# A change to a kernel

A Trainium2 kernel in raw Bass. Each change is traced through the code before it is run; then its result is given, and at the end why.

## The inputs

From the reference program:

~~~python
D_MODEL = 1024
BATCH = 1
SEQ = 128
DEPTH = 1
DEC_BATCH = 1
DEC_SEQ = 1024
PAST_LEN = 128
GRID_W = 64
D_FOURIER = 512
N_FOURIER_GROUPS = 8
FOURIER_GROUP = D_FOURIER // N_FOURIER_GROUPS
D_RWKV = D_MODEL - D_FOURIER
HEAD_SIZE = 64
N_RWKV_HEADS = D_RWKV // HEAD_SIZE
DECAY_LORA = 64
ICLR_LORA = 64
GATE_LORA = 128
D_RWKV_IN = 3 * D_RWKV + 2 * DECAY_LORA + 2 * ICLR_LORA + GATE_LORA
D_IN = D_FOURIER + D_RWKV_IN
D_FF = 2816
N_MOD = 9
RMS_EPS = 1e-6
GN_EPS = 64e-5
kernel_name = 'hybrid_fnet_rwkv7_diffusion_step'
_drawn_inputs = setup_inputs
def setup_inputs(seed: int = 0) -> dict:
    key = jax.random.key(seed)
    ks = jax.random.split(key, 32)
    f32 = jnp.float32
    def nrm(k, shape, s):
        return jax.random.normal(k, shape, f32) * s
    def unif(k, shape, lo, hi):
        return jax.random.uniform(k, shape, f32, lo, hi)
    L = DEPTH
    st_shape = (DEC_BATCH, DEPTH, N_RWKV_HEADS, HEAD_SIZE, HEAD_SIZE)
    return {
        'x_prompt': nrm(ks[0], (BATCH, SEQ, D_MODEL), 1.0),
        'x_sample': nrm(ks[1], (DEC_BATCH, DEC_SEQ, D_MODEL), 1.0),
        'state_fwd': nrm(ks[2], st_shape, 0.5),
        'state_bwd': nrm(ks[3], st_shape, 0.5),
        'c': nrm(ks[4], (DEC_BATCH, D_MODEL), 1.0),
        'c_ctx': nrm(ks[5], (D_MODEL,), 1.0),
        'w_mod': nrm(ks[6], (L, D_MODEL, N_MOD * D_MODEL), 0.5 * D_MODEL ** -0.5),
        'b_mod': nrm(ks[7], (L, N_MOD * D_MODEL), 0.02),
        'norm_g': 1.0 + nrm(ks[8], (L, 3, D_MODEL), 0.05),
        'ffn_w_gate': nrm(ks[9], (L, 2, D_MODEL, D_FF), D_MODEL ** -0.5),
        'ffn_w_up': nrm(ks[10], (L, 2, D_MODEL, D_FF), D_MODEL ** -0.5),
        'ffn_w_down': nrm(ks[11], (L, 2, D_FF, D_MODEL), D_FF ** -0.5),
        'w_in': nrm(ks[12], (L, D_MODEL, D_IN), D_MODEL ** -0.5),
        'shift_mu': unif(ks[13], (L, D_RWKV_IN), 0.2, 0.8),
        'decay_w0': unif(ks[14], (L, 2, D_RWKV), -6.0, -1.0),
        'decay_w2': nrm(ks[15], (L, 2, DECAY_LORA, D_RWKV), 0.5 * DECAY_LORA ** -0.5),
        'iclr_a0': nrm(ks[16], (L, 2, D_RWKV), 0.1),
        'iclr_a2': nrm(ks[17], (L, 2, ICLR_LORA, D_RWKV), 0.5 * ICLR_LORA ** -0.5),
        'gate_g2': nrm(ks[18], (L, GATE_LORA, D_RWKV), GATE_LORA ** -0.5),
        'k_k': 0.85 + nrm(ks[19], (L, D_RWKV), 0.05),
        'k_a': 1.0 + nrm(ks[20], (L, D_RWKV), 0.05),
        'r_k': nrm(ks[21], (L, D_RWKV), 0.1),
        'ln_x_w': 1.0 + nrm(ks[22], (L, D_RWKV), 0.05),
        'ln_x_b': nrm(ks[23], (L, D_RWKV), 0.02),
        'w_out': nrm(ks[24], (L, D_MODEL, D_MODEL), D_MODEL ** -0.5),
        'final_norm': 1.0 + nrm(ks[25], (D_MODEL,), 0.05),
    }
def setup_inputs(seed=0):
    import zlib
    import numpy as np
    out = dict(_drawn_inputs(seed))
    spreads = {}
    factors = {'state_fwd': 8.0, 'state_bwd': 8.0, 'ln_x_w': 8.0, 'ln_x_b': 34.479}
    for name, (base, spread) in spreads.items():
        noise = np.random.default_rng([zlib.crc32(name.encode()), seed]).standard_normal(out[name].shape)
        drawn = base * np.exp(spread * noise) if base else spread * noise
        out[name] = jnp.asarray(drawn.astype(out[name].dtype))
    for name, factor in factors.items():
        out[name] = (out[name] * factor).astype(out[name].dtype)
    return out
~~~

## The kernel

This version passes the check below. Parts that the changes do not touch are left out, as marked.

~~~python
from contextlib import ExitStack
from itertools import count
import numpy as np
import concourse.bass as bass
from concourse import mybir
ALU = mybir.AluOpType
ACT = mybir.ActivationFunctionType
F32 = mybir.dt.float32
F32R = mybir.dt.float32r
BF16 = mybir.dt.bfloat16
P = 128
D = 1024
KD = D // P
TS = 1024
TP = 128
T = TS + TP
NT = T // P
NC = 3
CW = T // NC
# ... lines 20 to 22 left out
GROUPS = FF // P // 2
# ... lines 24 to 31 left out
RMS_EPS = 1e-6
# ... lines 33 to 38 left out
C_ID, C_MASK, C_ONE, C_BLK, C_CLS = 0, 128, 384, 512, 640
# ... lines 40 to 61 left out
class Steps:
    def __init__(self, sem, names):
        self.sem, self.names, self.n = sem, list(names), 0
        self.count = {name: i + 1 for i, name in enumerate(self.names)}
        assert len(self.count) == len(self.names)
    def did(self, name, ins):
        assert self.names[self.n] == name, (self.names[self.n], name)
        self.n += 1
        ins.then_inc(self.sem, 1)
    def wait(self, eng, name):
        eng.wait_ge(self.sem, self.count[name])
class Stage:
    def __init__(self, nc):
        self.nc, self.sems, self.ctx = nc, [], ExitStack()
    def sem(self, name):
        s = self.ctx.enter_context(self.nc.semaphore(name))
        self.sems.append(s)
        return s
# ... lines 80 to 99 left out
        lo, hi = max(a, c * CW), min(b, (c + 1) * CW)
# ... lines 101 to 109 left out
        pe_t = Steps(pe_s, ["prm", "bias"] + [f"x{n}" for n in range(2 * NT)])
        dve_t = Steps(dve_s, ["prm", "bias"] + [f"x{n}" for n in range(0, 2 * NT, 2)])
        act_t = Steps(act_s, [f"x{n}" for n in range(1, 2 * NT, 2)])
        rows = [(io["c"], "c"), (io["c_ctx"].rearrange("(a n) -> a n", a=1), "c_ctx"),
                (io["norm_g"].rearrange("l i n -> (l i) n"), "norm_g"),
                (io["final_norm"].rearrange("(a n) -> a n", a=1), "final_norm"), (io["shift_mu"], "shift_mu"),
                (io["decay_w0"].rearrange("l i n -> (l i) n"), "w0"), (io["iclr_a0"].rearrange("l i n -> (l i) n"), "a0"),
                (io["k_k"], "k_k"), (io["k_a"], "k_a"), (io["r_k"], "r_k"), (io["ln_x_w"], "ln_w"), (io["ln_x_b"], "ln_b")]
# ... lines 118 to 167 left out
def mod_stage(nc, io, sb):
    SLOTS = 3
    with Stage(nc) as st, nc.psum_tensor("md_ps", [P, 4, 512], F32) as ps, \
# ... lines 171 to 173 left out
        c_zero, c_ready, summed, copied = st.sem("c_zero"), st.sem("c_ready"), st.sem("summed"), st.sem("copied")
        turned, quad_copied, own, done = st.sem("turned"), st.sem("quad_copied"), st.sem("own"), st.sem("done")
        wsrc = io["w_mod"].rearrange("l (k p) n -> p (l k) n", p=P)
        with st.block() as block:
# ... lines 178 to 190 left out
            def _(act):
                act.wait_ge(c_zero, 1)
                for s, name in enumerate(("c", "c_ctx")):
                    at, n = PRM[name]
# ... lines 195 to 215 left out
            def _(dve):
# ... lines 217 to 241 left out
                at, n = PRM["norm_g"]
                steps.did("sc", dve.tensor_scalar(mv[:, :, 1, :], mv[:, :, 1, :], 1.0, None, ALU.add))
                steps.wait(dve, "sc")
                for i in range(3):
                    m = mod[:, (3 * i + 1) * KD:(3 * i + 2) * KD, :]
                    last = dve.tensor_tensor(m, m, sb["prm"][:, at + i * KD:at + (i + 1) * KD].unsqueeze(2)
                                             .to_broadcast([P, KD, 2]), ALU.mult)
                steps.did("g", last)
# ... lines 250 to 269 stand in the diff
            return self.sb["prm"][:, at:at + 1]
        return self.sb["mod"][:, (3 * self.i + 1) * KD + k, s:s + 1]
    def shift(self, k, s):
# ... lines 273 to 339 stand in the diff
                                                                     rstd, ALU.mult, ALU.mult))
                continue
# ... lines 342 to 355 stand in the diff
    x = sb["x"]
    with Stage(nc) as st, nc.psum_tensor(f"ff_ps{f}", [P, 8, 512], F32) as ps, \
            nc.sbuf_tensor(f"ff_raw{f}", [P, RAW, D], F32) as raw, nc.sbuf_tensor(f"ff_whi{f}", [P, UNITS, D], F32R) as w_hi, \
            nc.sbuf_tensor(f"ff_wlo{f}", [P, UNITS, D], F32R) as w_lo, \
            nc.sbuf_tensor(f"ff_s{f}", [P, 4, CW], F32) as buf, nc.sbuf_tensor(f"ff_n{f}", [P, 2, T], F32) as tmp, \
            nc.sbuf_tensor(f"ff_uhi{f}", [P, 2, T], F32R) as hid_hi, nc.sbuf_tensor(f"ff_ulo{f}", [P, 2, T], F32R) as hid_lo, \
# ... lines 362 to 368 stand in the diff
        gate_free, up_free, down_free = st.sem("gate_free"), st.sem("up_free"), st.sem("down_free")
        hid_hi_s, hid_lo_s = st.sem("hid_hi_s"), st.sem("hid_lo_s")
        TILES, DOWNS = 2 * NC, NC * KD
        def unit_src(g, u):
            if u in (D0, D1):
                return io["ffn_w_down"][0, f, bass.ds((g * 2 + (u - D0)) * P, P), :]
# ... lines 375 to 379 left out
        with st.block() as block:
            @block.sync
            def _(sp):
                for u in range(RAW):
                    sp.dma_start(unit_dst(raw, u, u), unit_src(0, u)).then_inc(raw_in[u], 16)
                def rest(g):
                    for u in range(RAW, UNITS):
                        sp.wait_ge(w_lo_s, g * UNITS + (u - RAW + 1))
                        sp.dma_start(unit_dst(raw, u, u % RAW), unit_src(g, u)).then_inc(raw_in[u % RAW], 16)
                with sp.Fori(0, GROUPS - 1) as g:
                    rest(g)
                    for u in range(RAW):
                        sp.wait_ge(w_lo_s, g * UNITS + (u + RAW + 1))
                        sp.dma_start(unit_dst(raw, u, u), unit_src(g + 1, u)).then_inc(raw_in[u], 16)
# ... lines 394 to 404 stand in the diff
                            if c == 0:
                                pe.wait_ge(w_lo_s, g * UNITS + (u + 1))
                            pe.wait_ge(free, g * TILES + (t + 1))
                            for k in range(KD):
                                ks = slice(k * P, (k + 1) * P)
                                last = mm3(pe, ps[:, base + t % 2, 0:CW], w_hi[:, u, ks], w_lo[:, u, ks],
                                           h_hi[:, k, cols], h_lo[:, k, cols], k == 0, k == KD - 1)
                            last.then_inc(done, 1)
                    for n in range(DOWNS):
                        c, o = n // KD, n % KD
                        if n == 0:
                            pe.wait_ge(w_lo_s, g * UNITS + UNITS)
                        if o == 0:
                            pe.wait_ge(hid_lo_s, g * TILES + (NC + c + 1))
                        pe.wait_ge(down_free, g * DOWNS + (n + 1))
                        for m in range(2):
                            os = slice(o * P, (o + 1) * P)
                            cols = slice(c * CW, (c + 1) * CW)
# ... lines 423 to 432 stand in the diff
                def split(g, u):
                    act.wait_ge(raw_in[u % RAW], (g * 2 + (u // RAW + 1)) * 16)
                    act.activation(w_hi[:, u, :], raw[:, u % RAW, :], ACT.Copy).then_inc(w_hi_s, 1)
                def hidden(g, t):
                    act.wait_ge(gate_done, g * TILES + (t + 1))
                    act.wait_ge(up_free, g * TILES + (t + 1))
                    act.activation(silu[:, t % 2, :], ps[:, t % 2, 0:CW], ACT.Silu).then_inc(gate_free, 1)
                    m, c = t // NC, t % NC
                    act.wait_ge(up_free, g * TILES + (t + 3))
# ... lines 442 to 466 stand in the diff
            @block.vector
            def _(dve):
                dve.sem_inc(up_free, 2)
                def split(g, u):
                    dve.wait_ge(w_hi_s, g * UNITS + (u + 1))
                    dve.tensor_tensor(w_lo[:, u, :], raw[:, u % RAW, :], w_hi[:, u, :].bitcast(F32), ALU.subtract)\
                       .then_inc(w_lo_s, 1)
                def hidden(g, t):
                    m, c = t // NC, t % NC
                    dve.wait_ge(gate_free, g * TILES + (t + 3))
                    dve.wait_ge(up_done, g * TILES + (t + 1))
                    dve.tensor_tensor(hid[:, t % 2, :], ps[:, 2 + t % 2, 0:CW], silu[:, t % 2, :], ALU.mult)\
                       .then_inc(up_free, 1)
                    dve.wait_ge(hid_hi_s, g * TILES + (t + 1))
                    dve.tensor_tensor(hid_lo[:, m, c * CW:(c + 1) * CW], hid[:, t % 2, :],
                                      hid_hi[:, m, c * CW:(c + 1) * CW].bitcast(F32), ALU.subtract).then_inc(hid_lo_s, 1)
                def update(g, n):
                    c, o = n // KD, n % KD
                    dve.wait_ge(down_done, g * DOWNS + (n + 1))
                    for s, a, b in parts(c):
                        xs = x[:, o, c * CW + a:c * CW + b]
                        last = dve.scalar_tensor_tensor(xs, ps[:, 4 + n % 4, a:b],
                                                        sb["mod"][:, (3 * (2 * f) + 2) * KD + o, s:s + 1], xs,
# ... lines 490 to 516 stand in the diff
def project_stage(nc, io, sb, h_hi, h_lo, zd, u):
    RAW = 2
    with Stage(nc) as st, nc.psum_tensor("pj_ps", [P, 8, 512], F32) as ps, \
            nc.sbuf_tensor("pj_raw", [P, RAW, D], F32) as raw, nc.sbuf_tensor("pj_whi", [P, 2, D], F32R) as w_hi, \
# ... lines 521 to 527 stand in the diff
        z_copied, shifted, own, mu_s, z_free = st.sem("z_copied"), st.sem("shifted"), st.sem("own"), st.sem("mu_s"), st.sem("z_free")
        wsrc = io["w_in"][0].rearrange("(k p) n -> p k n", p=P)
        NU = NP
        PAIRS, LAST = NZ // 2, NZ - 1
        ADDS = 6
        TILES = NZ + NU
# ... lines 534 to 537 left out
        with st.block() as block:
            @block.sync
            def _(sp):
# ... lines 541 to 554 left out
                for n in range(2 * AHEAD, NZ):
                    store(n, n % 2)
                    if n + 4 < TILES:
                        sp.wait_ge(w_lo_s, n + 3)
                        load(sp, n + 4, n % 2)
                sp.wait_ge(z_out[0], 16 * (PAIRS + 1))
# ... lines 561 to 571 stand in the diff
                            ks = slice(k * P, (k + 1) * P)
# ... lines 573 to 580 stand in the diff
                    tile(n, n % 2)
            @block.scalar
            def _(act):
                act.sem_inc(chunk_free, 2 * NC)
                def z_tile(i, b):
                    act.wait_ge(z_free, i + 1)
                    for c in range(NC):
                        act.wait_ge(chunk_done, i * NC + (c + 1))
                        act.activation(z[:, b, c * CW:(c + 1) * CW], ps[:, 4 * b + c, 0:CW], ACT.Copy).then_inc(chunk_free, 1)
# ... lines 590 to 601 stand in the diff
                        upper(i * 2 + b + 2, b, (i + 2) * 16)
                for n in range(2 * PAIRS, TILES):
# ... lines 604 to 613 left out
            def _(dve):
                dve.sem_inc(z_free, 2)
                at, _n = PRM["shift_mu"]
# ... lines 617 to 625 left out
                def lower(i, b):
                    dve.wait_ge(w_hi_s, i + 1)
                    dve.tensor_tensor(w_lo[:, b, :], raw[:, b, :], w_hi[:, b, :].bitcast(F32), ALU.subtract).then_inc(w_lo_s, 1)
                def z_tile(i, b, stored):
# ... lines 630 to 641 left out
                    for n, (dst, src, j) in enumerate(adds):
                        dve.wait_ge(own, i * ADDS + (n + 1))
                        ins = dve.scalar_tensor_tensor(dst, src, m[:, j:j + 1], dst, ALU.mult, ALU.add)
                        if n < ADDS - 1:
                            ins.then_inc(own, 1)
                        else:
# ... lines 648 to 659 stand in the diff
                with dve.Fori(1, PAIRS) as i:
                    for b in range(2):
                        z_tile(i * 2 + b, b, i * 16)
                        lower(i * 2 + (b + 2), b)
                z_tile(LAST, LAST % 2, 16 * PAIRS)
                for n in range(2 * PAIRS + 2, TILES):
                    lower(n, n % 2)
def fourier_stage(nc, io, sb, u, md):
    H = TS // 2
    HT = H // P
    with Stage(nc) as st, nc.psum_tensor("fo_ps", [P, 8, 512], F32) as ps, \
            nc.sbuf_tensor("fo_f", [P, 2, 256], F32) as feat, nc.sbuf_tensor("fo_eo", [P, 2, NP, H], F32) as eo, \
            nc.sbuf_tensor("fo_t", [P, HT, 2, NP, P], F32) as f, nc.sbuf_tensor("fo_fp", [P, NP, 256], F32) as fp, \
# ... lines 673 to 679 left out
        pe_t = Steps(st.sem("pe_s"), ["p0", "p1", "h"] + TOK + ["prompt", "mid"] + [f"{n}{j}" for j in range(NP) for n in "SC"])
        dve_t = Steps(st.sem("dve_s"), ["zero", "first", "e", "o"] + [n for n in TOK if n[0] == "e"] + ["mid"] +
                      [f"{n}{j}" for j in range(NP) for n in ("plus", "minus")])
        act_t = Steps(st.sem("act_s"), ["p0", "p1", "h"] + [n for n in TOK if n[0] == "o"] + ["prompt"] +
                      [f"S{j}" for j in range(NP)])
        with st.block() as block:
# ... lines 686 to 698 left out
            def _(pe):
# ... lines 700 to 708 left out
                for n, name in enumerate(TOK):
                    a, t = n // HT, n % HT
                    bank = (3 + n) % 8
# ... lines 712 to 748 left out
                dve_t.did("first", dve.tensor_copy(eo[:, 0, :, 0:1], u[:, :, 0:1]))
# ... lines 750 to 796 left out
        act_t = Steps(st.sem("act_s"), [f"m{k}" for k in range(KD)] + [f"w{o}" for o in range(KD)])
        dve_t = Steps(st.sem("dve_s"), [f"m{k}" for k in range(KD)] + ["w0", "w1"] +
                      [n for o in range(KD) for n in [f"x{o}_{c}" for c in range(NC)] + [f"w{o + 2}"] * (o + 2 < KD)])
        pe_t = Steps(st.sem("pe_s"), [f"o{o}_{c}" for o in range(KD) for c in range(NC)])
# ... lines 801 to 845 left out
                def lower(o):
                    act_t.wait(dve, f"w{o}")
                    dve_t.did(f"w{o}", dve.tensor_tensor(w_lo[:, o % 2, :], raw[:, o % 2, :],
                                                         w_hi[:, o % 2, :].bitcast(F32), ALU.subtract))
# ... lines 850 to 862 left out
    def __init__(self, nc, ctx):
        def sbuf(name, shape, dt=F32):
            return ctx.enter_context(nc.sbuf_tensor("rw_" + name, shape, dt))
        self.lora = sbuf("lora", [P, 3, T])
        self.reset = sbuf("reset", [P, T], BF16)
        self.w2, self.a2, self.g2 = sbuf("w2", [P, P]), sbuf("a2", [P, P]), sbuf("g2", [P, P])
        self.pp = sbuf("pp", [P, 10])
        self.pn = sbuf("pn", [P, 10])
        self.kk = sbuf("kk", [P, T])
        self.sq = sbuf("sq", [P, T])
        self.bonus = sbuf("bonus", [P, T])
        self.inv = sbuf("inv", [P, 2 * NT])
        self.rkv = sbuf("rkv", [P, 3, T])
        self.ar = sbuf("ar", [P, 2, 2, T])
        self.bk = sbuf("bk", [P, 2, NCH, 2, HS])
        self.gr = sbuf("gr", [P, 2, 2, NCH, 2 * HS])
        self.bt = sbuf("bt", [P, 2, NCH, P])
        self.sv = sbuf("sv", [P, 2, 2, NCH, HS])
        wt = sbuf("wt", [P, 2, 2, NCH, HS])
        self.wt = wt[0:HS]
        self.work = sbuf("work", [P, 6144])
        self.pc = sbuf("pc", [P, 2, NCH])
        self.m = sbuf("m", [P, 2, 2, HS])
        self.mp = sbuf("mp", [P, 2, HS])
        self.m0 = sbuf("m0", [P, 2, HS])
        self.st = sbuf("st", [P, 2, HS])
        w = wt[:, :, :, :, :].rearrange("p d h c n -> p (d h c n)")
        g = self.gr[:, :, :, :, :].rearrange("p d h c n -> p (d h c n)")
        self.sw, self.ai = [[w[:, n * T:(n + 1) * T] for n in (m, m + 1)] for m in (0, 2)]
        self.e1, self.e2 = [[g[:, n * T:(n + 1) * T] for n in (m, m + 1)] for m in (0, 2)]
# ... lines 893 to 898 left out
        last = pe.matmul(ps[:, 2 * t:2 * t + 2], x[:, t * P:(t + 1) * P], sb["cst"][:, C_BLK:C_BLK + P:HS],
                         start=True, stop=True)
# ... lines 901 to 903 left out
        last = pe.matmul(ps[:, t * P:(t + 1) * P], wide[:, (c * NC + t) * P:(c * NC + t + 1) * P],
                         sb["cst"][:, C_ID:C_ID + P], start=True, stop=True)
# ... lines 906 to 928 left out
    def __init__(self, st, io, sb, rw, zd, p, ps):
        self.io, self.sb, self.rw, self.zd, self.p, self.ps = io, sb, rw, zd, p, ps
        self.z_in, self.w_in = [st.sem(f"z_in{n}") for n in range(3)], [st.sem(f"w_in{n}") for n in range(2)]
        self.pe_t = Steps(st.sem("prep_pe"), self.ITEMS)
        self.act_t = Steps(st.sem("prep_act"), ["kraw", "sq"] + [x for i in range(NCH) for x in self.act_names(i)])
        self.dve_t = Steps(st.sem("prep_dve"), ["pn", "ka1"] + [x for i in range(NCH) for x in self.dve_names(i)])
# ... lines 935 to 944 left out
        return (self.act_t if name[0] in "wa" else self.dve_t)
# ... lines 946 to 948 left out
        rw, cols = self.rw, bass.ds(self.p * P, P)
# ... lines 950 to 952 left out
        for dst, name, sem in ((rw.w2, "decay_w2", self.w_in[0]), (rw.a2, "iclr_a2", self.w_in[1])):
            sp.dma_start(dst[:, :], self.io[name][0].rearrange("d i n -> (d i) n")[:, cols]).then_inc(sem, 16)
    def pe(self, pe, i):
        rw = self.rw
        for name in self.items(i):
            n = self.ITEMS.index(name)
            if n >= 2:
                before = self.ITEMS[n - 2]
                self.of(before).wait(pe, before)
            bank = self.ps[:, n % 2, :]
            if name == "ss":
                self.act_t.wait(pe, "sq")
                last = head_sums(pe, self.sb, bank, rw.sq[:, :])
            else:
                c = int(name[-1])
                if name[0] in "wa":
                    d, which = int(name[1]), "wa".index(name[0])
                    rows = slice(HS * d, HS * d + HS)
                    pe.wait_ge(self.w_in[which], 16)
                    last = pe.matmul(bank[:, 0:CW], (rw.w2, rw.a2)[which][rows, :], rw.lora[rows, which, c * CW:(c + 1) * CW],
                                     start=True, stop=True)
                else:
                    self.dve_t.wait(pe, "wide")
                    last = spread(pe, self.sb, bank, rw.sq[:, :], c)
            self.pe_t.did(name, last)
# ... lines 978 to 1066 left out
        act_t = Steps(st.sem("act_s"), ["P0", "iP0", "P1", "iP1", "Pp0", "Pp1"])
        dve_t = Steps(st.sem("dve_s"), ["pp"] + [f"{n}{d}" for d in range(2) for n in ("pc", "R", "Lp", "B", "K")] +
                      ["A0", "A1", "bonus"])
# ... lines 1070 to 1118 left out
        pe_t = Steps(st.sem("pe_s"), [x for n in range(2 * NG) for x in ([f"g{n}", f"b{n}"] + [f"v{n}"] * (n < NG))] + ["m0"])
        dve_t = Steps(st.sem("dve_s"), [f"g{n}" for n in range(2 * NG)] + ["m0"])
        act_t = Steps(st.sem("act_s"), [x for n in range(2 * NG) for x in ([f"b{n}"] + [f"v{n}"] * (n < NG))])
# ... lines 1122 to 1194 left out
        tmp = work[0:2 * U, 0:2048].rearrange("p (b i j) -> p b i j", b=2, i=B)
# ... lines 1196 to 1282 left out
        at = rw.bk[0:HS, :, :, :, :].rearrange("p d c b n -> p d c (b n)")
        NB = 2 * U // 8
        pe_t = Steps(st.sem("pe_s"), ["f0", "f1", "w0", "w1"] + [f"z{n}" for n in range(NB)] + [f"u{n}" for n in range(NB)] +
                     [f"a{n}" for n in range(6)])
        dve_t = Steps(st.sem("dve_s"), ["f0", "w0"] + [f"z{n}" for n in range(0, NB, 2)] + [f"u{n}" for n in range(0, NB, 2)] +
                      [f"a{n}" for n in range(0, 6, 2)])
        act_t = Steps(st.sem("act_s"), ["f1", "w1"] + [f"z{n}" for n in range(1, NB, 2)] + [f"u{n}" for n in range(1, NB, 2)] +
                      [f"a{n}" for n in range(1, 6, 2)])
        both = lambda n: dve_t if n % 2 == 0 else act_t
        first = lambda d: slice(0, B) if d == 0 else slice(B, HS)
# ... lines 1293 to 1382 left out
        pe_t = Steps(st.sem("pe_s"), [x for i in range(NCH) for x in (f"S{i}_0", f"S{i}_1", f"M{i}_0", f"Y{i}_0", f"M{i}_1", f"Y{i}_1")] +
                     ["st0", "st1"])
        dve_t = Steps(st.sem("dve_s"), ["zero"] + [x for i in range(NCH) for x in
                                                   [f"S{i}_0", f"S{i}_1"] + [f"M{i}_0", f"M{i}_1"]])
        act_t = Steps(st.sem("act_s"), [f"Y{i}_{d}" for i, d in SD] + ["st0", "st1"])
# ... lines 1388 to 1491 left out
def rw_finish(nc, sb, rw, md, p):
    y, yb, wide, c2 = (rw.work[:, n * T:(n + 1) * T] for n in range(4))
    b3 = lambda t: t.rearrange("p (c n) -> p c n", c=NC)
    pp = lambda n: rw.pp[:, PP[n]:PP[n] + 1]
    inv = rw.mp[:, 0, 0:2 * NT]
    with Stage(nc) as st, nc.psum_tensor(fresh("p_ps"), [P, 8, 512], F32) as ps:
        lo, hi = ps[:, 0:3, 0:CW], ps[:, 3:6, 0:CW]
        pe_t = Steps(st.sem("pe_s"), ["mean", "gate", "var", "rstd"])
# ... lines 1500 to 1565 left out
def mixer(nc, io, sb, zd, md):
    with nc.sbuf_tensor("mx_u", [P, NP, T], F32) as u:
        with nc.sbuf_tensor("h1_hi", [P, KD, T], F32R) as h_hi, nc.sbuf_tensor("h1_lo", [P, KD, T], F32R) as h_lo:
            project_stage(nc, io, sb, h_hi, h_lo, zd, u)
        fourier_stage(nc, io, sb, u, md)
# ... lines 1571 to 1610 stand in the diff
                    sp.wait_ge(copied[0], t + 1)
                    sp.wait_ge(copied[1], t + 1)
                    dst = io["y_sample"][0, t * P:(t + 1) * P, :] if t * P < TS else io["y_prompt"][0, :, :]
                    sp.dma_start(dst, rows[:, t % 4, :]).then_inc(stored[t % 4], 16)
                for n in range(4):
                    sp.wait_ge(stored[n], 16 * len(range(n, NT, 4)))
def program(nc, io, upto=99):
    with ExitStack() as ctx:
        def keep(name, shape, dt=F32):
            return ctx.enter_context(nc.sbuf_tensor(name, shape, dt))
# ... lines 1621 to 1625 left out
        with nc.sbuf_tensor("x", [P, KD, T], F32) as x:
# ... lines 1627 to 1629 left out
            with nc.sbuf_tensor("h0_hi", [P, KD, T], F32R) as h_hi, nc.sbuf_tensor("h0_lo", [P, KD, T], F32R) as h_lo:
# ... lines 1631 to 1634 left out
        with nc.sbuf_tensor("x_again", [P, KD, T], F32) as x:
# ... lines 1636 to 1638 left out
            if upto >= 3:
                with nc.sbuf_tensor("h2_hi", [P, KD, T], F32R) as h_hi, nc.sbuf_tensor("h2_lo", [P, KD, T], F32R) as h_lo:
# ... lines 1641 to 1659 left out
~~~

## The check

Each version is built for the chip and then run in the instruction-level simulator with its race detector on. The run must end, and the outputs must be finite and agree with the reference within bounds. A version can fail by a data race, a semaphore race, a deadlock, NaN or inf, wrong values, a read of memory that it has not written, or a refusal by the build. The simulator fills memory that was never written with NaN and refuses most reads of bytes that still belong to an earlier tile.

## Change 1, to the kernel above

~~~diff
--- before.py
+++ after.py
@@ -250,20 +250,34 @@
                 steps.did("h0", dve.tensor_scalar(mv[:, 0, 2, :], mv[:, 0, 2, :], 0.5, None, ALU.mult))
                 steps.did("h2", dve.tensor_scalar(mv[:, 2, 2, :], mv[:, 2, 2, :], 0.5, None, ALU.mult))
 class Norm:
-    def __init__(self, st, sb, i, h_hi, h_lo, tmp, inv, ps, banks):
-        self.sb, self.i, self.h_hi, self.h_lo, self.tmp, self.inv, self.ps, self.banks = \
-            sb, i, h_hi, h_lo, tmp, inv, ps, banks
-        ck = [(c, k) for c in range(NC) for k in range(KD)]
+    def __init__(self, st, sb, i, h_hi, h_lo, tmp, inv, ps, stats, banks):
+        self.sb, self.i, self.h_hi, self.h_lo, self.inv, self.ps, self.stats, self.banks = \
+            sb, i, h_hi, h_lo, inv, ps, stats, banks
+        self.sq, self.nrm, self.acc = tmp
         self.final = h_lo is None
-        self.pe_t = Steps(st.sem("norm_pe"), ["sum"] + [f"wide{c}" for c in range(NC)])
-        self.act_t = Steps(st.sem("norm_act"), [f"sq{k}" for k in range(KD)] + ["sqrt"] +
-                           [f"hi{c}_{k}" for c, k in ck if not self.final])
-        names = []
-        for c in range(NC):
-            names += [x for k in range(KD) for x in ([f"n{c}_{k}"] + ([f"lo{c}_{k - 1}"] if k else []))]
-            names += [f"lo{c}_{KD - 1}"]
-        self.dve_t = Steps(st.sem("norm_dve"), [f"acc{k}" for k in range(1, KD)] + ["ms", "inv", "wide"] +
-                           [n for n in names if n[0] == "n" or not self.final])
+        self.pe_t = Steps(st.sem("norm_pe"), [f"{n}{c}" for c in range(NC) for n in ("sum", "wide")])
+        self.act_t = Steps(st.sem("norm_act"), [
+            *self.names("sq", 0, 0, KD), *self.names("sq", 1, 0, KD // 2), "sqrt0", *self.names("sq", 1, KD // 2, KD),
+            *self.hi(0, 0, 3), "sqrt1", *self.hi(0, 3, KD),
+            *[x for k in range(4) for x in (*self.names("sq", 2, 2 * k, 2 * k + 2), *self.hi(1, k, k + 1))],
+            *self.hi(1, 4, 6), "sqrt2", *self.hi(1, 6, KD), *self.hi(2, 0, KD)])
+        self.dve_t = Steps(st.sem("norm_dve"), [
+            *self.names("acc", 0, 1, KD), *self.names("acc", 1, 1, KD // 2), "ms0", *self.names("acc", 1, KD // 2, KD),
+            "inv0", "wide0", *self.chunk(0, 0, 2), "ms1", *self.chunk(0, 2, 4), "inv1", *self.chunk(0, 4, 5), "wide1",
+            *self.chunk(0, 5, KD + 1),
+            *[x for k in range(4) for x in (*self.names("acc", 2, max(1, 2 * k), 2 * k + 2), *self.chunk(1, k, k + 1))],
+            *self.chunk(1, 4, 6), "ms2", *self.chunk(1, 6, 7), "inv2", *self.chunk(1, 7, 8), "wide2",
+            *self.chunk(1, 8, KD + 1), *self.chunk(2, 0, KD + 1)])
+    @staticmethod
+    def names(name, c, first, last):
+        return [f"{name}{c}_{k}" for k in range(first, last)]
+    def hi(self, c, first, last):
+        return [] if self.final else self.names("hi", c, first, last)
+    def chunk(self, c, first, last):
+        out = []
+        for k in range(first, last):
+            out += [f"n{c}_{k}"] * (k < KD) + [f"lo{c}_{k - 1}"] * (k > 0 and not self.final)
+        return out
     def scale(self, k, s):
         if self.final:
             at = PRM["final_norm"][0] + k
@@ -273,67 +287,105 @@
         return self.sb["mod"][:, 3 * self.i * KD + k, s:s + 1]
     def ready(self, eng, c):
         self.dve_t.wait(eng, f"n{c}_{KD - 1}" if self.final else f"lo{c}_{KD - 1}")
-    def temp(self, c, k):
+    def temp(self, t, c, k):
         n = (c * KD + k) % 3
-        return self.tmp[1][:, n * CW:(n + 1) * CW]
-    def bank(self, c):
-        return self.banks[(c + 1) % len(self.banks)]
-    def pe(self, pe):
-        self.dve_t.wait(pe, f"acc{KD - 1}")
-        for t in range(NT):
-            last = pe.matmul(self.ps[:, self.banks[0], t:t + 1], self.tmp[2][:, t * P:(t + 1) * P],
-                             self.sb["cst"][:, C_ONE:C_ONE + 1], start=True, stop=True)
-        self.pe_t.did("sum", last)
-        self.dve_t.wait(pe, "wide")
-        for c in range(NC):
-            if c >= len(self.banks):
-                self.dve_t.wait(pe, f"n{c - len(self.banks)}_{KD - 1}")
+        return t[:, n * CW:(n + 1) * CW]
+    def pe(self, pe, c):
+        for c in ((0, 1), (2, ), ())[c]:
+            self.dve_t.wait(pe, f"acc{c}_{KD - 1}")
+            for t in range(NC):
+                last = pe.matmul(self.ps[:, self.stats, c * NC + t:c * NC + t + 1],
+                                 self.acc[:, (c * NC + t) * P:(c * NC + t + 1) * P],
+                                 self.sb["cst"][:, C_ONE:C_ONE + 1], start=True, stop=True)
+            self.pe_t.did(f"sum{c}", last)
+            self.dve_t.wait(pe, f"wide{c}")
             for t in range(NC):
                 at = (c * NC + t) * P
-                last = pe.matmul(self.ps[:, self.bank(c), t * P:(t + 1) * P], self.tmp[0][:, at:at + P],
+                last = pe.matmul(self.ps[:, self.banks[c], t * P:(t + 1) * P], self.acc[:, at:at + P],
                                  self.sb["cst"][:, C_ID:C_ID + P], start=True, stop=True)
             self.pe_t.did(f"wide{c}", last)
-    def act_squares(self, act):
-        for k in range(KD):
-            if k >= 2:
-                self.dve_t.wait(act, f"acc{max(k - 2, 1)}")
-            self.act_t.did(f"sq{k}", act.activation(self.tmp[k % 2], self.sb["x"][:, k, :], ACT.Square))
-    def act_sqrt(self, act):
-        self.dve_t.wait(act, "ms")
-        self.act_t.did("sqrt", act.activation(self.inv[:, :], self.inv[:, :], ACT.Sqrt))
+    def act_squares(self, act, c, first, last):
+        for k in range(first, last):
+            if c or k >= 3:
+                n, kk = divmod(c * KD + k - 3, KD)
+                self.dve_t.wait(act, f"acc{n}_{max(kk, 1)}")
+            self.act_t.did(f"sq{c}_{k}", act.activation(self.temp(self.sq, c, k), self.sb["x"][:, k, c * CW:(c + 1) * CW],
+                                                        ACT.Square))
+    def act_sqrt(self, act, c):
+        self.dve_t.wait(act, f"ms{c}")
+        inv = self.inv[:, c * NC:(c + 1) * NC]
+        self.act_t.did(f"sqrt{c}", act.activation(inv, inv, ACT.Sqrt))
+    def act_head(self, act):
+        self.act_squares(act, 0, 0, KD)
+        self.act_squares(act, 1, 0, KD // 2)
+        self.act_sqrt(act, 0)
+        self.act_squares(act, 1, KD // 2, KD)
     def act_chunk(self, act, c):
         for k in range(KD):
+            if c == 0 and k == 3:
+                self.act_sqrt(act, 1)
+            if c == 1 and k < 4:
+                self.act_squares(act, 2, 2 * k, 2 * k + 2)
+            if c == 1 and k == 6:
+                self.act_sqrt(act, 2)
+            if self.final:
+                continue
             self.dve_t.wait(act, f"n{c}_{k}")
             for s, a, b in parts(c):
-                last = act.activation(self.h_hi[:, k, c * CW + a:c * CW + b], self.temp(c, k)[:, a:b],
+                last = act.activation(self.h_hi[:, k, c * CW + a:c * CW + b], self.temp(self.nrm, c, k)[:, a:b],
                                       ACT.Identity, bias=self.shift(k, s))
             self.act_t.did(f"hi{c}_{k}", last)
-    def dve_sums(self, dve):
-        for k in range(1, KD):
-            self.act_t.wait(dve, f"sq{k}")
+    def dve_sums(self, dve, c, first, last):
+        acc = self.acc[:, c * CW:(c + 1) * CW]
+        for k in range(max(first, 1), last):
+            self.act_t.wait(dve, f"sq{c}_{k}")
             if k > 1:
-                self.dve_t.wait(dve, f"acc{k - 1}")
-            self.dve_t.did(f"acc{k}", dve.tensor_tensor(self.tmp[2], self.tmp[0] if k == 1 else self.tmp[2],
-                                                        self.tmp[k % 2], ALU.add))
-        self.pe_t.wait(dve, "sum")
-        self.dve_t.did("ms", dve.tensor_scalar(self.inv[:, :], self.ps[:, self.banks[0], 0:NT], RMS_EPS, None, ALU.add))
-    def dve_wide(self, dve):
-        self.act_t.wait(dve, "sqrt")
-        self.dve_t.did("inv", dve.reciprocal(self.inv[:, :], self.inv[:, :]))
-        self.dve_t.wait(dve, "inv")
-        self.dve_t.did("wide", dve.tensor_copy(self.tmp[0].rearrange("p (t n) -> p t n", t=NT),
-                                               self.inv[:, :].unsqueeze(2).to_broadcast([P, NT, P])))
+                self.dve_t.wait(dve, f"acc{c}_{k - 1}")
+            self.dve_t.did(f"acc{c}_{k}", dve.tensor_tensor(acc, self.temp(self.sq, c, 0) if k == 1 else acc,
+                                                            self.temp(self.sq, c, k), ALU.add))
+    def dve_mean(self, dve, c):
+        self.pe_t.wait(dve, f"sum{c}")
+        cols = slice(c * NC, (c + 1) * NC)
+        self.dve_t.did(f"ms{c}", dve.tensor_scalar(self.inv[:, cols], self.ps[:, self.stats, cols], RMS_EPS, None, ALU.add))
+    def dve_inverse(self, dve, c):
+        self.act_t.wait(dve, f"sqrt{c}")
+        inv = self.inv[:, c * NC:(c + 1) * NC]
+        self.dve_t.did(f"inv{c}", dve.reciprocal(inv, inv))
+    def dve_widen(self, dve, c):
+        self.dve_t.wait(dve, f"inv{c}")
+        self.dve_t.did(f"wide{c}", dve.tensor_copy(
+            self.acc[:, c * CW:(c + 1) * CW].rearrange("p (t n) -> p t n", t=NC),
+            self.inv[:, c * NC:(c + 1) * NC].unsqueeze(2).to_broadcast([P, NC, P])))
+    def dve_head(self, dve):
+        self.dve_sums(dve, 0, 1, KD)
+        self.dve_sums(dve, 1, 1, KD // 2)
+        self.dve_mean(dve, 0)
+        self.dve_sums(dve, 1, KD // 2, KD)
+        self.dve_inverse(dve, 0)
+        self.dve_widen(dve, 0)
     def dve_chunk(self, dve, c):
         def lower(k):
             self.act_t.wait(dve, f"hi{c}_{k}")
             for s, a, b in parts(c):
                 cols = slice(c * CW + a, c * CW + b)
-                last = dve.scalar_tensor_tensor(self.h_lo[:, k, cols], self.temp(c, k)[:, a:b],
+                last = dve.scalar_tensor_tensor(self.h_lo[:, k, cols], self.temp(self.nrm, c, k)[:, a:b],
                                                 self.shift(k, s), self.h_hi[:, k, cols].bitcast(F32), ALU.add, ALU.subtract)
             self.dve_t.did(f"lo{c}_{k}", last)
-        self.pe_t.wait(dve, f"wide{c}")
-        rstd, x = self.ps[:, self.bank(c), 0:CW], self.sb["x"]
-        for k in range(KD):
+        rstd, x = self.ps[:, self.banks[c], 0:CW], self.sb["x"]
+        extra = {(0, 2): (self.dve_mean, 1), (0, 4): (self.dve_inverse, 1), (0, 5): (self.dve_widen, 1),
+                 (1, 6): (self.dve_mean, 2), (1, 7): (self.dve_inverse, 2), (1, 8): (self.dve_widen, 2)}
+        for k in range(KD + 1):
+            if (c, k) in extra:
+                what, n = extra[c, k]
+                what(dve, n)
+            if c == 1 and k < 4:
+                self.dve_sums(dve, 2, 2 * k, 2 * k + 2)
+            if k == KD:
+                if not self.final:
+                    lower(KD - 1)
+                continue
+            if k == 0:
+                self.pe_t.wait(dve, f"wide{c}")
             if self.final:
                 cols = slice(c * CW, (c + 1) * CW)
                 self.dve_t.did(f"n{c}_{k}", dve.scalar_tensor_tensor(self.h_hi[:, k, cols], x[:, k, cols], self.scale(k, 0),
@@ -342,14 +394,11 @@
             if c * KD + k >= 3:
                 self.dve_t.wait(dve, "lo{}_{}".format(*divmod(c * KD + k - 3, KD)))
             for s, a, b in parts(c):
-                last = dve.scalar_tensor_tensor(self.temp(c, k)[:, a:b],
-                                                x[:, k, c * CW + a:c * CW + b], self.scale(k, s), rstd[:, a:b],
-                                                ALU.mult, ALU.mult)
+                last = dve.scalar_tensor_tensor(self.temp(self.nrm, c, k)[:, a:b], x[:, k, c * CW + a:c * CW + b],
+                                                self.scale(k, s), rstd[:, a:b], ALU.mult, ALU.mult)
             self.dve_t.did(f"n{c}_{k}", last)
             if k:
                 lower(k - 1)
-        if not self.final:
-            lower(KD - 1)
 def ffn_stage(nc, io, sb, f, h_hi, h_lo):
     UNITS, RAW = 6, 3
     G0, U0, G1, U1, D0, D1 = range(UNITS)
@@ -362,7 +411,8 @@
             nc.sbuf_tensor(f"ff_inv{f}", [P, NT], F32) as inv:
         silu, hid = buf[:, 0:2, :], buf[:, 2:4, :]
         norm = Norm(st, sb, 2 * f, h_hi, h_lo,
-                    [tmp[:, 0, :], buf[:, :, :].rearrange("p n c -> p (n c)")[:, 0:T], tmp[:, 1, :]], inv, ps, (4, 5, 6, 7))
+                    [tmp[:, 0, :], buf[:, :, :].rearrange("p n c -> p (n c)")[:, 0:T], tmp[:, 1, :]], inv, ps, 4,
+                    (5, 6, 7))
         raw_in = [st.sem(f"raw_in{n}") for n in range(RAW)]
         w_hi_s, w_lo_s = st.sem("w_hi_s"), st.sem("w_lo_s")
         gate_done, up_done, down_done = st.sem("gate_done"), st.sem("up_done"), st.sem("down_done")
@@ -394,11 +444,12 @@
                 rest(GROUPS - 1)
             @block.tensor
             def _(pe):
-                def group(g):
+                def group(g, first):
                     for t in range(TILES):
                         m, c = t // NC, t % NC
                         cols = slice(c * CW, (c + 1) * CW)
-                        if m == 0:
+                        if first and m == 0:
+                            norm.pe(pe, c)
                             norm.ready(pe, c)
                         for which, base, free, done in ((G0, 0, gate_free, gate_done), (U0, 2, up_free, up_done)):
                             u = which + 2 * m
@@ -423,10 +474,9 @@
                             last = mm3(pe, ps[:, 4 + n % 4, 0:CW], w_hi[:, D0 + m, os], w_lo[:, D0 + m, os],
                                        hid_hi[:, m, cols], hid_lo[:, m, cols], m == 0, m == 1)
                         last.then_inc(down_done, 1)
-                norm.pe(pe)
-                with pe.Fori(0, GROUPS - 1) as g:
-                    group(g)
-                group(GROUPS - 1)
+                group(0, True)
+                with pe.Fori(1, GROUPS) as g:
+                    group(g, False)
             @block.scalar
             def _(act):
                 act.sem_inc(gate_free, 2)
@@ -442,25 +492,27 @@
                     act.wait_ge(down_free, g * DOWNS + 4)
                     act.activation(hid_hi[:, m, c * CW:(c + 1) * CW], hid[:, t % 2, :], ACT.Copy).then_inc(hid_hi_s, 1)
                 def group(g, last):
-                    for m in range(2):
-                        for c in range(NC):
-                            hidden(g, m * NC + c)
-                        if not last:
-                            act.wait_ge(up_done, g * TILES + NC * (m + 1))
-                            split(g + 1, G0 + 2 * m)
-                            split(g + 1, U0 + 2 * m)
+                    for t in range(TILES):
+                        hidden(g, t)
+                        if t == NC - 1:
+                            act.wait_ge(up_done, g * TILES + NC)
+                            split(g, D0)
+                            split(g, D1)
+                        if t == NC + 1 and not last:
+                            split(g + 1, G0)
+                            split(g + 1, U0)
                     if not last:
-                        act.wait_ge(down_done, g * DOWNS + DOWNS)
-                        split(g + 1, D0)
-                        split(g + 1, D1)
-                norm.act_squares(act)
+                        act.wait_ge(up_done, g * TILES + TILES)
+                        split(g + 1, G1)
+                        split(g + 1, U1)
+                norm.act_head(act)
                 split(0, G0)
-                norm.act_sqrt(act)
+                norm.act_chunk(act, 0)
                 split(0, U0)
-                for c in range(NC):
-                    norm.act_chunk(act, c)
-                for u in range(2, UNITS):
-                    split(0, u)
+                norm.act_chunk(act, 1)
+                split(0, G1)
+                norm.act_chunk(act, 2)
+                split(0, U1)
                 with act.Fori(0, GROUPS - 1) as g:
                     group(g, False)
                 group(GROUPS - 1, True)
@@ -490,27 +542,28 @@
                                                         ALU.mult, ALU.add)
                     last.then_inc(down_free, 1)
                 def group(g, last):
-                    for m in range(2):
-                        for c in range(NC):
-                            hidden(g, m * NC + c)
-                        if not last:
-                            split(g + 1, G0 + 2 * m)
-                            split(g + 1, U0 + 2 * m)
+                    for t in range(TILES):
+                        hidden(g, t)
+                        if t == NC - 1:
+                            split(g, D0)
+                            split(g, D1)
+                        if t == NC + 1 and not last:
+                            split(g + 1, G0)
+                            split(g + 1, U0)
                     for n in range(DOWNS):
                         update(g, n)
-                    if not last:
-                        split(g + 1, D0)
-                        split(g + 1, D1)
-                norm.dve_sums(dve)
+                        if n in (7, 15) and not last:
+                            split(g + 1, G1 if n == 7 else U1)
+                norm.dve_head(dve)
                 split(0, G0)
-                norm.dve_wide(dve)
+                norm.dve_chunk(dve, 0)
                 split(0, U0)
-                for c in range(NC):
-                    norm.dve_chunk(dve, c)
+                norm.dve_chunk(dve, 1)
+                split(0, G1)
+                norm.dve_chunk(dve, 2)
+                split(0, U1)
                 norm.ready(dve, NC - 1)
                 dve.sem_inc(down_free, 4)
-                for u in range(2, UNITS):
-                    split(0, u)
                 with dve.Fori(0, GROUPS - 1) as g:
                     group(g, False)
                 group(GROUPS - 1, True)
@@ -521,7 +574,7 @@
             nc.sbuf_tensor("pj_wlo", [P, 2, D], F32R) as w_lo, nc.sbuf_tensor("pj_z", [P, 2, T], F32) as z, \
             nc.sbuf_tensor("pj_zo", [P, 2, T], F32) as zo, nc.sbuf_tensor("pj_mu", [P, NZ, 7], F32) as mu, \
             nc.sbuf_tensor("pj_n", [P, 3, T], F32) as tmp, nc.sbuf_tensor("pj_inv", [P, NT], F32) as inv:
-        norm = Norm(st, sb, 1, h_hi, h_lo, [tmp[:, n, :] for n in range(3)], inv, ps, (3, 7))
+        norm = Norm(st, sb, 1, h_hi, h_lo, [tmp[:, n, :] for n in range(3)], inv, ps, 6, (7, 3, 5))
         raw_in = [st.sem(f"raw_in{n}") for n in range(RAW)]
         z_out = [st.sem(f"z_out{n}") for n in range(2)]
         w_hi_s, w_lo_s, chunk_done, chunk_free = st.sem("w_hi_s"), st.sem("w_lo_s"), st.sem("chunk_done"), st.sem("chunk_free")
@@ -561,11 +614,12 @@
                 sp.wait_ge(z_out[1], 16 * PAIRS)
             @block.tensor
             def _(pe):
-                def tile(i, b):
+                def tile(i, b, first=False):
                     pe.wait_ge(w_lo_s, i + 1)
                     for c in range(NC):
                         cols = slice(c * CW, (c + 1) * CW)
-                        if b == 0:
+                        if first:
+                            norm.pe(pe, c)
                             norm.ready(pe, c)
                         pe.wait_ge(chunk_free, i * NC + (c + 1))
                         for k in range(KD):
@@ -573,8 +627,9 @@
                             last = mm3(pe, ps[:, 4 * b + c, 0:CW], w_hi[:, b, ks], w_lo[:, b, ks],
                                        h_hi[:, k, cols], h_lo[:, k, cols], k == 0, k == KD - 1)
                         last.then_inc(chunk_done, 1)
-                norm.pe(pe)
-                with pe.Fori(0, PAIRS) as i:
+                tile(0, 0, True)
+                tile(1, 1)
+                with pe.Fori(1, PAIRS) as i:
                     for b in range(2):
                         tile(i * 2 + b, b)
                 for n in range(2 * PAIRS, TILES):
@@ -590,12 +645,12 @@
                 def upper(i, b, count):
                     act.wait_ge(raw_in[b], count)
                     act.activation(w_hi[:, b, :], raw[:, b, :], ACT.Copy).then_inc(w_hi_s, 1)
-                norm.act_squares(act)
+                norm.act_head(act)
                 upper(0, 0, 16)
-                norm.act_sqrt(act)
+                norm.act_chunk(act, 0)
                 upper(1, 1, 16)
-                for c in range(NC):
-                    norm.act_chunk(act, c)
+                norm.act_chunk(act, 1)
+                norm.act_chunk(act, 2)
                 with act.Fori(0, PAIRS) as i:
                     for b in range(2):
                         z_tile(i * 2 + b, b)
@@ -648,12 +703,12 @@
                             ins.then_inc(shifted, 1)
                     dve.wait_ge(shifted, i + 1)
                     dve.sem_inc(z_free, 1)
-                norm.dve_sums(dve)
+                norm.dve_head(dve)
                 lower(0, 0)
-                norm.dve_wide(dve)
+                norm.dve_chunk(dve, 0)
                 lower(1, 1)
-                for c in range(NC):
-                    norm.dve_chunk(dve, c)
+                norm.dve_chunk(dve, 1)
+                norm.dve_chunk(dve, 2)
                 for b in range(2):
                     z_tile(b, b, None)
                     lower(b + 2, b)
@@ -1571,40 +1626,45 @@
 def out_stage(nc, io, sb, y):
     with Stage(nc) as st, nc.psum_tensor("ou_ps", [P, 8, 512], F32) as ps, nc.sbuf_tensor("ou_y", [P, 4, D], F32) as rows, \
             nc.sbuf_tensor("ou_n", [P, 3, T], F32) as tmp, nc.sbuf_tensor("ou_inv", [P, NT], F32) as inv:
-        norm = Norm(st, sb, 3, y, None, [tmp[:, n, :] for n in range(3)], inv, ps, (6, 7))
+        norm = Norm(st, sb, 3, y, None, [tmp[:, n, :] for n in range(3)], inv, ps, 4, (5, 6, 7))
         turned, stored = st.sem("turned"), [st.sem(f"stored{n}") for n in range(4)]
         copied = {0: st.sem("copied_dve"), 1: st.sem("copied_act")}
         with st.block() as block:
             @block.tensor
             def _(pe):
-                norm.pe(pe)
                 for n in range(2 * NT):
                     t, half = n // 2, n % 2
-                    norm.ready(pe, t // NC)
-                    if n >= 6:
-                        pe.wait_ge(copied[n % 2], (n - 6) // 2 + 1)
+                    if n % (2 * NC) == 0:
+                        norm.pe(pe, t // NC)
+                        norm.ready(pe, t // NC)
+                    if n >= 4:
+                        pe.wait_ge(copied[n % 2], (n - 4) // 2 + 1)
                     for k in range(4):
-                        last = pe.transpose(ps[:, n % 6, k * P:(k + 1) * P], y[:, half * 4 + k, t * P:(t + 1) * P],
+                        last = pe.transpose(ps[:, n % 4, k * P:(k + 1) * P], y[:, half * 4 + k, t * P:(t + 1) * P],
                                             sb["cst"][:, C_ID:C_ID + P])
                     last.then_inc(turned, 1)
-            def copy(eng, half, do):
-                for t in range(NT):
+            def copy(eng, half, c, do):
+                for t in range(c * NC, (c + 1) * NC):
                     eng.wait_ge(turned, 2 * t + half + 1)
                     if t >= 4:
                         eng.wait_ge(stored[t % 4], 16 * (t // 4))
-                    do(rows[:, t % 4, half * 512:(half + 1) * 512], ps[:, (2 * t + half) % 6, :]).then_inc(copied[half], 1)
+                    do(rows[:, t % 4, half * 512:(half + 1) * 512], ps[:, (2 * t + half) % 4, :]).then_inc(copied[half], 1)
             @block.vector
             def _(dve):
-                norm.dve_sums(dve)
-                norm.dve_wide(dve)
+                norm.dve_head(dve)
                 for c in range(NC):
                     norm.dve_chunk(dve, c)
-                copy(dve, 0, dve.tensor_copy)
+                    if c:
+                        copy(dve, 0, c - 1, dve.tensor_copy)
+                copy(dve, 0, NC - 1, dve.tensor_copy)
             @block.scalar
             def _(act):
-                norm.act_squares(act)
-                norm.act_sqrt(act)
-                copy(act, 1, lambda o, i: act.activation(o, i, ACT.Copy))
+                norm.act_head(act)
+                for c in range(NC):
+                    norm.act_chunk(act, c)
+                    if c:
+                        copy(act, 1, c - 1, lambda o, i: act.activation(o, i, ACT.Copy))
+                copy(act, 1, NC - 1, lambda o, i: act.activation(o, i, ACT.Copy))
             @block.sync
             def _(sp):
                 for t in range(NT):
~~~

### Trace

1. The hunks in order.
 - `Norm`: one pass over T becomes three chunk passes. `tmp` becomes `sq`, `nrm`, `acc`. A `stats` bank is added, with one bank per chunk. Step lists `norm_pe`, `norm_act`, `norm_dve` are rebuilt.
 - `ffn_stage`: stats 4, banks (5,6,7). PE peels `group(0, True)`. ACT and DVE reorder the unit splits.
 - `project_stage`: stats 6, banks (7,3,5). PE peels `tile(0, 0, True)` and `tile(1, 1)`. ACT and DVE interleave chunks with `upper`/`lower`.
 - `out_stage`: stats 4, banks (5,6,7). Transposes rotate over 4 banks instead of 6. Copies are interleaved with chunks.

2. Step lists against emission, since `did` asserts order. ACT: sq0_0..7, sq1_0..3, sqrt0, sq1_4..7. Then hi0_0..2, sqrt1 (`c == 0 and k == 3`), hi0_3..7. Then pairs of sq2 before hi1_0..3, hi1_4,5, sqrt2, hi1_6,7, hi2. This equals the list. DVE chunk 0: n0, n1, lo0, ms1, n2, lo1, n3, lo2, inv1, n4, lo3, wide1, then the rest to lo7. Chunk 1 has acc2 before each of k=0..3, ms2 at 6, inv2 at 7, wide2 at 8 before lo1_7. These match too. PE: sum0, wide0, sum1, wide1, sum2, wide2. No assertion fires.

3. Is the three-slot `sq` ring safe? sq1_0 has index 8, slot 2, and waits on index 5, acc0_5, the last reader of slot 2. sq0_3 waits on acc0_1, which read slots 0 and 1. sq2_0 (index 16) waits on acc1_5. `nrm` slots wait on lo of index-3, which itself waited on the ACT reader. `acc` chunk c is overwritten by wide{c} after inv{c}, sqrt{c}, ms{c}, sum{c}, so PE has read it. The ring is ordered.

4. Does the stats bank collide? sum1 follows `wait wide0`, and wide0 follows ms0 in the DVE count. sum2 waits on acc2_7, later than ms1. The Trainium skill's PSUM page makes two engines on one bank and quadrant an error, but these accesses never overlap.

5. `ffn_stage`, first trip. PE t=0 calls `norm.pe(pe, 0)` before any `wait_ge(w_lo_s, ...)`, so sum0 needs only acc0_7. wide1 comes from DVE chunk 0 after split G0. sum2 and wide2 are issued at t=1, before gate 1. PE t=2 needs gate_free 3, hence Silu 0, hence ACT's chunk 2 and split U1. DVE chunk 2 needs wide2, already issued. No cycle here.
 Silu 0 overwrites buf 0, last read by lo2_5. ACT's wait for n2_7 covers lo2_5 because n2_7 comes after it. Silu 1 overwrites buf 1, read by lo2_6. It comes after ACT's `act.wait_ge(up_free, g * TILES + (t + 3))`, which needs DVE's hidden 0. Ordered.

6. Unit splits in `ffn_stage`. Count order stays G0,U0,G1,U1,D0,D1. In group g, D0 is overwritten after up_done reaches g*6+3. On PE that lies after group g-1's downs, and matmuls complete in program order. G0/U0 of g+1 also lie behind that wait, G1/U1 behind g*6+6. For raw, unit 3 of g+1 needs w_lo_s (g+1)*6+1, given by G0. In the middle of the updates DVE's `split(g + 1, G1)` needs ACT past hidden 5, which depends on nothing later. Last group: the `not last` splits are skipped. This stage runs through.

7. `project_stage`, PE. `tile` now reads
 `pe.wait_ge(w_lo_s, i + 1)`, then `for c in range(NC):`, then `if first: norm.pe(pe, c)`.
 The first PE instruction is therefore `wait_ge(w_lo_s, 1)`. sum0 is behind it. The removed line `norm.pe(pe)` formerly stood before the loop, ahead of any w_lo_s wait.

8. Who raises w_lo_s to 1? The printed increment is in `lower`: `...ALU.subtract).then_inc(w_lo_s, 1)`. The first call is `lower(0, 0)`, placed after `norm.dve_head(dve)`. `dve_head` does dve_sums(0), dve_sums(1, 1, 4), then `dve_mean(0)`, whose first line is `self.pe_t.wait(dve, f"sum{c}")`. With c=0 that is norm_pe ≥ 1, which PE gives only inside `norm.pe(pe, 0)`.
 So PE holds at w_lo_s ≥ 1 with the value 0, and DVE holds at norm_pe ≥ 1 with the value 0. ACT reaches sqrt0 and holds for ms0 from DVE. Nothing else can run.

9. Could a seed of w_lo_s hide in the omitted lines? SP's `wait_ge(w_lo_s, n + 3)` before `load(sp, n + 4, n % 2)` frees the slot of tile n+2 exactly when n+3 lowers have finished. A seed would break that and the PE meaning of `i + 1`. The count fits an unseeded semaphore.

10. `out_stage`, as a second place. PE transposes n=0..3, then at n=4 waits `copied[0]` ≥ (4-4)//2+1 = 1. DVE's first copy is `copy(dve, 0, 0, ...)`, after `dve_chunk(dve, 1)`. Chunk 1 at k=6 runs `dve_mean(2)`, which needs sum2. sum2 is in `norm.pe(pe, 1)`, called at `n % (2 * NC) == 0`, so n=6, behind the n=4 wait. That is a second cycle: four banks hold only tiles t=0 and 1, while the chunk has three.

11. Project banks, for completeness: tile(1,1) writes 4,5,6 after tile 0's `ready` for chunk 2, so reads of 5 and 6 have ended. No collision.

12. Ranking. The first ffn stage traces clean, with legal operands in its new accesses. The cycle in `project_stage` (PE on w_lo_s 1, DVE on sum0) is met on every schedule, before the one in `out_stage`. The forecast is that the version hangs, whether the build or the simulator reports it.

Verdict before the run: it deadlocks (chance of passing: 3 in 100).

### Result

The version deadlocked.

~~~text
DeadlockException: Deadlock detected!
simulate(): machine quiescent with 18 timeline(s) still parked — deadlock:
  core 0 I-2450: parked on SemWait { wait: SyncWait { sync_type: semaphore, id: 149, ant_name: Some("w_lo_s"), wait_mode: sem_ge_imm, wait_value: Some(1), wait_reg: None }, receive_overhead_ns: 0 }
  core 0 I-2523: parked on SemWait { wait: SyncWait { sync_type: semaphore, id: 149, ant_name: Some("w_lo_s"), wait_mode: sem_ge_imm, wait_value: Some(1), wait_reg: None }, receive_overhead_ns: 12 }
  core 0 I-3287: parked on SemWait { wait: SyncWait { sync_type: semaphore, id: 143, ant_name: Some("norm_dve"), wait_mode: sem_ge_imm, wait_value: Some(11), wait_reg: None }, receive_overhead_ns: 8 }
[cut]
~~~

## Trying a fix

Step 8 found it: `w_lo_s` 1 is PE's first wait in `project_stage`, and `norm_dve` 11 is ACT's wait for `ms0` (7 + 3 + 1). A repair must issue `sum0` before waiting for weights. Step 10's second cycle, in `out_stage`, needs `sum2` before transpose 4 as long as transpose 4 waits for DVE's first copy and that copy stands behind `dve_chunk(dve, 1)`.

~~~diff
--- before.py
+++ after.py
@@ -616,5 +616,4 @@
             def _(pe):
                 def tile(i, b, first=False):
-                    pe.wait_ge(w_lo_s, i + 1)
                     for c in range(NC):
                         cols = slice(c * CW, (c + 1) * CW)
@@ -622,4 +621,6 @@
                             norm.pe(pe, c)
                             norm.ready(pe, c)
+                        if c == 0:
+                            pe.wait_ge(w_lo_s, i + 1)
                         pe.wait_ge(chunk_free, i * NC + (c + 1))
                         for k in range(KD):
@@ -1635,6 +1636,7 @@
                 for n in range(2 * NT):
                     t, half = n // 2, n % 2
+                    if n in (0, 4):
+                        norm.pe(pe, n // 4)
                     if n % (2 * NC) == 0:
-                        norm.pe(pe, t // NC)
                         norm.ready(pe, t // NC)
                     if n >= 4:
~~~

PE now issues `sum0`, `wide0`, `sum1` and `wide1` before it waits for `w_lo_s`, so `dve_head` ends and `lower(0, 0)` runs. In `out_stage`, `sum2` and `wide2` precede the wait for `copied[0]`; DVE and ACT then finish chunk 1 and copy tiles 0 and 1. Statistics banks stay apart from the transposes' banks 0 to 3, and no space or step count changes. The remaining risk is a race or a left-out line in stages that the hang kept from running. Chance of passing: 87 in 100.

The patched version passed the check.

The run confirms that both stages end under the race detector and agree with the reference; it was not run on a chip. The patch cures the fault and gives up no part of the change. Transpose 4 now also stands behind PE's `wide2` matmuls, which wait for DVE's `wide2` step; DVE's first copy, which it awaits, already lay behind that step in DVE's chunk 1. The try's "must" is too strict: `upper(0, 0)` ahead of ACT's wait for `ms0`, together with `lower(0, 0)` ahead of DVE's wait for `sum0`, would break the first cycle as well (not run). The `out_stage` hunk was not tested alone, so the run does not prove its need.

## Why change 1 failed

The rule that decides the case is that an instruction behind an unmet wait on its own engine does not issue. Change 1 put PE's wait for `w_lo_s` at 1 ahead of `sum0`, while `lower(0, 0)`, which raises `w_lo_s`, stands behind DVE's wait for `sum0`. In the earlier kernel `norm.pe(pe)` stood ahead of the loops in both stages, which protected these waits.

The Trainium skill's architecture page says that engines synchronize only through semaphores, so a chip would hang as well (not run).

The trace in hindsight. The forecast was right. Steps 7 and 8 decided it, and they hold. Step 9 argued about left-out lines; the waits parked on `w_lo_s` at 1 settle that no seed had raised it.

Step 10's second cycle recounts: the transpose n=4 needs `copied[0]` at 1, the first copy follows `dve_chunk(dve, 1)`, and that needs `sum2`, which was issued at n=6. The failing run stopped before it, so that cycle was never seen in a run. The patched version does not have it, since it calls `norm.pe(pe, 1)` at n=4, ahead of the wait for `copied`.

To carry over. When a call that feeds another engine moves, into a loop body or elsewhere, list the waits that now stand ahead of it, and check that none depends on an increment which any engine issues only after the call's result, whether directly or through further engines.
